# A change to a kernel

A Trainium2 kernel in raw Bass. Each change is traced through the code before it is run; then its result is given, and at the end why.

## The inputs

From the reference program:

~~~python
D_MODEL = 1024
BATCH = 1
SEQ = 512
DEPTH = 1
N_META = 16
GLA_H = 4
GLA_DK = D_MODEL // 2 // GLA_H
GLA_DV = D_MODEL // GLA_H
GLA_LR = 16
GLA_TAU = 16.0
GLA_CHUNK = 64
DSA_H = 16
DSA_DH = D_MODEL // DSA_H
DSA_Q_LORA = D_MODEL // 4
DSA_KV_LAT = D_MODEL // 8
IDX_H = 8
IDX_D = 64
TOPK_MAX = 256
QBLK = 128
ML_H = 4
ML_DK = D_MODEL // 2 // ML_H
ML_DV = D_MODEL // ML_H
ML_CONV = 4
ML_CHUNK = 64
T5_BUCKETS = 32
T5_MAX_DIST = 128
D_FF = 4 * D_MODEL
EPS = 1e-6
NEG = -1e30
COL_SPLITS = (
    GLA_H * GLA_DK, GLA_H * GLA_DK, GLA_H * GLA_DV, GLA_H * GLA_DV, GLA_LR,
    DSA_Q_LORA, DSA_KV_LAT, IDX_D, IDX_H,
    ML_H * ML_DK, ML_H * ML_DK, ML_H * ML_DV, ML_H * ML_DV, ML_H, ML_H,
    D_MODEL, D_MODEL, D_MODEL,
)
N_COLS = sum(COL_SPLITS)
kernel_name = "hybrid_gla_dsa_mlstm_trunk"
~~~

The reference program's inputs, by name, type and shape:

~~~text
x: float32 [1, 512, 1024]
meta_tokens: float32 [16, 1024]
t5_bias: float32 [32, 16]
g_pre_mix: float32 [1, 1024]
w_in: float32 [1, 1024, 9696]
b_in: float32 [1, 9696]
w_gla_a2: float32 [1, 16, 512]
b_gla_a: float32 [1, 512]
g_gla_head: float32 [1, 256]
w_br_gla: float32 [1, 1024, 1024]
g_dsa_q: float32 [1, 256]
w_dsa_uq: float32 [1, 256, 2048]
w_idx_q: float32 [1, 256, 512]
g_dsa_kv: float32 [1, 128]
w_dsa_uv: float32 [1, 16, 128, 64]
idx_ln_g: float32 [1, 64]
idx_ln_b: float32 [1, 64]
w_br_dsa: float32 [1, 1024, 1024]
ml_conv: float32 [1, 4, 1024]
ml_f_bias: float32 [1, 4]
g_ml_head: float32 [1, 256]
w_br_ml: float32 [1, 1024, 1024]
w_out: float32 [1, 1024, 1024]
g_post_mix: float32 [1, 1024]
g_pre_mlp: float32 [1, 1024]
w_up: float32 [1, 1024, 4096]
w_down: float32 [1, 4096, 1024]
g_post_mlp: float32 [1, 1024]
~~~

## The kernel

This version passes the check below. Parts that the changes do not touch are left out, as marked.

~~~python
import concourse.bass as bass
from concourse import mybir
from contextlib import ExitStack
FP32 = mybir.dt.float32
F32R = mybir.dt.float32r
BF16 = mybir.dt.bfloat16
U32 = mybir.dt.uint32
ACT = mybir.ActivationFunctionType
ALU = mybir.AluOpType
D = 1024
SEQ = 512
META = 16
ALL = META + SEQ
HALF = ALL // 2
P = 128
KT = D // P
QT = SEQ // P
# ... lines 18 to 20 left out
DSA_H = 16
IDX_H = 8
# ... lines 23 to 27 left out
LPITCH = 656
# ... lines 29 to 31 left out
TILE_AT = [0, 112, 240, 368, 496]
TILE_ROWS = [112, 128, 128, 128, META]
TILE_KEYS = [128, 256, 384, 512, ALL]
BIAS_AT = [368, 256, 128, 0]
LEVELS = [64, 32, 16, 8, 4, 2, 1]
# ... lines 37 to 60 left out
COLUMNS = {"gq": C_GQ, "gk": C_GK, "gr": C_GR, "cq": C_CQ, "ckv": C_CKV, "ik": C_IK, "mq": C_MQ, "mk": C_MK,
           "mo": C_MO, "gate": C_GATE}
WIDTHS = {"ik": 64, "ig": 64, "ib": 64}
def row_sources(a, name, count, src):
    if name == "small":
        return [((0, 32 * n), a[src][0:1, c0:c0 + 32]) for n, c0 in enumerate(SMALL)]
    if name == "fb":
        return [((0, 64), a[src][0:1, 0:HEADS])]
    w = WIDTHS.get(name, P)
    if src == "ml_conv":
        return [((8 * k, 0), a[src][0, k:k + 1, :].rearrange("k (t p) -> (k t) p", p=P)) for k in range(4)]
    c0 = COLUMNS.get(name, 0)
    part = a[src][0, c0:c0 + count * w].rearrange("(t p) -> t p", p=w)
    if w == 64:
        return [((0, 0), part), ((0, 64), part)]
    return [((0, 0), part)]
# ... lines 77 to 83 stand in the diff
        self.kind, self.m, self.kt, self.both, self.rhs, self.off, self.width = kind, m, kt, both, rhs, off, width
def plan():
    chunks, tiles = [], {}
    state = {"done": 0, "slot": 0, "freed": [0, 0]}
    def tile(name, use, new=0, kind="F", **k):
        t = Tile(kind, **k)
        t.chunks = list(use)
# ... lines 91 to 101 left out
    def chunk(src, c0, ncol, kt=KT, k0=0, twice=False):
        chunks.append(dict(src=src, c0=c0, n=ncol, kt=kt, k0=k0, twice=twice, end=None))
        return len(chunks) - 1
    def feature(name, src, c0, m=P, kt=KT, both=False, twice=False, rhs="x"):
# ... lines 106 to 120 left out
    chunks.append(dict(src="w_in", c0=None, n=P, kt=KT, k0=0, twice=False, end=None))
    tile("small", [len(chunks) - 1], 1, both=True)
# ... lines 123 to 126 left out
    for m in range(4):
        tile(f"iq{m}", [c], int(m == 3), kind="F", m=P, kt=2, both=False, rhs="cq", off=m * P, width=512)
    latents = {}
    def query(h):
        if h // 4 not in latents:
            latents[h // 4] = chunk("w_dsa_uq", h // 4 * 512, 512, 2)
        tile(f"uq{h}", [latents[h // 4]], int(h % 4 == 3), kind="F", m=P, kt=2, both=False, rhs="cq", off=h % 4 * P, width=512)
    def gate(name):
        m = int(name[2:])
        feature(name, "w_in", (C_MO if name[:2] == "mo" else C_GATE + D) + m * P)
# ... lines 137 to 142 stand in the diff
        gate(name)
    for m in range(8):
        feature(f"yb{m}", "w_br_dsa", m * P, rhs="y")
    def gla(h):
        feature(f"gq{h}", "w_in", C_GQ + h * DK)
        feature(f"gk{h}", "w_in", C_GK + h * DK, both=True)
        tile(f"gg{h}", [], 0, kind="G")
    def pairs(name, c0, h):
        for v in range(2):
            feature(f"{name}{2 * h + v}", "w_in", c0 + (2 * h + v) * P)
    def gates(name, c0, m0, m1):
# ... lines 154 to 214 left out
def build(nc, a, line, scratch, rows, out):
    chunks, real, tl = plan()
    ctx = ExitStack()
    with ctx:
        def sb(name, shape, dt=FP32):
            return ctx.enter_context(nc.sbuf_tensor(name, shape, dt))
        def sem(name):
            return ctx.enter_context(nc.semaphore(name))
        def region(offset, specs):
            with ExitStack() as r:
                if offset:
                    r.enter_context(nc.sbuf_tensor(f"below_{specs[0][0]}", [P, offset // 4], FP32))
                return [r.enter_context(nc.sbuf_tensor(n, sh, dt)) for n, sh, dt in specs]
# ... lines 228 to 230 left out
        ident = sb("ident", [P, P])
# ... lines 232 to 240 left out
        small = sb("small", [P, ALL])
# ... lines 242 to 245 left out
        YO = MIXO + KT * SEQ * 4
        LO = YO + DSA_H * SEQ * 4
        PTO = LO + 4 * ALL * 4
        KVO = PTO + (2 * QT + 1) * 2 * P * 4
        xh, xl, mix = region(XO, [("xh", [P, KT, ALL], F32R), ("xl", [P, KT, ALL], F32R), ("mix", [P, KT, SEQ], FP32)])
        rline, oh, t5 = region(MIXO, [("rline", [DSA_H, LPITCH], FP32), ("oh", [BUCKETS, LINE], FP32),
                                      ("t5", [BUCKETS, DSA_H], FP32)])
        (table, L, PT, PTm, kvT, kvn, kvm, keep, low, psm, prec, q4, qlat, S, top8, rl, wi, stage) = region(YO, [
            ("table", [P, DSA_H, SEQ], FP32), ("L", [P, 4, ALL], FP32), ("PT", [P, 2, QT, 2 * P], FP32),
            ("PTm", [META, 2 * P], FP32), ("kvT", [P, ALL], FP32), ("kvn", [P, QT, P], FP32),
            ("kvm", [META, P], FP32), ("keep", [P, QT, ALL], BF16), ("low", [P, 72], FP32), ("psm", [P, 72], FP32),
            ("prec", [P, 72], FP32), ("q4", [P, 2, P], FP32), ("qlat", [P, DSA_H, SEQ], FP32), ("S", [P, QT, ALL], FP32),
# ... lines 258 to 266 stand in the diff
        (qi,) = region(QO, [("qi", [P, 4, SEQ], FP32)])
        rk, ckv, ki, sqk = region(SO, [("rk", [P, ALL], FP32), ("ckv", [P, ALL], FP32), ("ki", [P, ALL], FP32),
                                       ("sqk", [P, ALL], FP32)])
        rq, xc = region(SO + QT * ALL * 4 + 64, [("rq", [P, SEQ], FP32), ("xc", [P, ALL], FP32)])
        X, Xm, gbc, junk, brow, ss = region(QO, [
            ("X", [P, QT, D], FP32), ("Xm", [META, D], FP32), ("gbc", [P, D], FP32), ("junk", [P, D], FP32),
            ("brow", [NROW, P], FP32), ("ss", [P, QT + 1], FP32)])
        mixh, mixl = region(XO, [("mixh", [P, KT, SEQ], F32R), ("mixl", [P, KT, SEQ], F32R)])
        yh, yl = region(YO, [("yh", [P, KT, SEQ], F32R), ("yl", [P, KT, SEQ], F32R)])
        AO = YO + 2 * KT * SEQ * 4
        (sgate, gtmp, vb, qh, kh, vh, vm, AT, ATm, sqo, rso, on, km) = region(AO, [
# ... lines 278 to 312 left out
        PA = [ctx.enter_context(nc.psum_tensor(f"PA{i}", [P, 1024], FP32)) for i in range(2)]
# ... lines 314 to 317 left out
        def two(t, n=P):
# ... lines 319 to 324 left out
        raw_in = [sem(f"raw_in{i}") for i in range(NRAW)]
        hi_done, split_done, gemm_done = sem("hi_done"), sem("split_done"), sem("gemm_done")
        gfree = [sem(f"gfree{i}") for i in range(2)]
        act_c, dve_c, pool_c = sem("act_chain"), sem("dve_chain"), sem("pool_chain")
        row_zero, ld_rows, ld_line = sem("row_zero"), sem("ld_rows"), sem("ld_line")
        ld_x, ld_pre = [sem(f"ld_x{t}") for t in range(QT + 1)], sem("ld_pre")
        masks, f16_ok = sem("masks"), sem("first16_ok")
        col_ps, col_ok, ss_zero, rs_ok, xn_ok = sem("col_ps"), sem("col_ok"), sem("ss_zero"), sem("rs_ok"), sem("xn_ok")
        xt_ps, xh_ok, xl_ok = sem("xt_ps"), sem("xh_ok"), sem("xl_ok")
        line_ps, line_ok, table_in = sem("line_ps"), sem("line_ok"), sem("table_in")
        line_out, line_rep = sem("line_out"), sem("line_rep")
        cqsq, kvsq, xcsq, ssq_ps = sem("cqsq"), sem("kvsq"), sem("xcsq"), sem("ssq_ps")
        rq_ok, rk_ok, xc_ok = sem("rq_ok"), sem("rk_ok"), sem("xc_ok")
        cqs_ok, kvT_ok, kn_ok, kvn_ps, kvn_ok = sem("cqs_ok"), sem("kvT_ok"), sem("kn_ok"), sem("kvn_ps"), sem("kvn_ok")
        hold_out, ld_mo, mo_sig = sem("hold_out"), sem("ld_mo"), sem("mo_sig")
        q4_ok, tail_in, gb_sig = sem("q4_ok"), sem("tail_in"), sem("gb_sig")
# ... lines 341 to 347 stand in the diff
        km_ok, sum_sq, av_ps, av_sq, av_ss, av_rs, on_ok = sem("km_ok"), sem("sum_sq"), sem("av_ps"), sem("av_sq"), sem("av_ss"), sem("av_rs"), sem("on_ok")
        sg_ok, silu_ok, y_ok, gate_ok, mix_ok = sem("sg_ok"), sem("silu_ok"), sem("y_ok"), sem("gate_ok"), sem("mix_ok")
        ld_v, zpad, cv_ok, cs_ok, qk_ok = sem("ld_v"), sem("zpad"), sem("cv_ok"), sem("cs_ok"), sem("qk_ok")
        fa_ok, fl_ok, u_ok, M_ok, uT_ps, uT_ok = sem("fa_ok"), sem("fl_ok"), sem("u_ok"), sem("M_ok"), sem("uT_ps"), sem("uT_ok")
        rows_out, mb_ok, md_ok, em_in, em_ok = sem("rows_out"), sem("mb_ok"), sem("md_ok"), sem("em_in"), sem("em_ok")
        s_ps, w_ok, at_ok, dn_ok, dn_sq = sem("s_ps"), sem("w_ok"), sem("at_ok"), sem("dn_ok"), sem("dn_sq")
        ms_ok, ms_d, M_one = sem("ms_ok"), sem("ms_d"), sem("M_one")
        ld_h, ld_g, tok_done, o_ss, h_ok, n_ok = sem("ld_h"), sem("ld_g"), sem("tok_done"), sem("o_ss"), sem("h_ok"), sem("n_ok")
        nt_ps, nh_ok, nl_ok = sem("nt_ps"), sem("nh_ok"), sem("nl_ok")
        U_ok, uh_ok, ul_ok, fin, out_done = sem("U_ok"), sem("uh_ok"), sem("ul_ok"), sem("fin"), sem("out_done")
# ... lines 358 to 364 stand in the diff
            return max(g + 1 - 2 * NHEADS2, 0)
        def pt_a_after(g):
            return g + 1 + (g == TAIL)
        def pairs_of(t, g):
            return t.rearrange("p (s n) -> p s n", s=2)[:, :, 0:TILE_ROWS[g // NHEADS2]]
        @block.sync
        def _(sp):
            for t in range(QT):
                sp.dma_start(X[:, t, :], a["x"][0, t * P:(t + 1) * P, :]).then_inc(ld_x[t], 16)
                if t == 0:
                    sp.dma_start(gbc[:, :], a["g_pre_mix"].broadcast_to([P, D])).then_inc(ld_pre, 16)
            sp.dma_start(Xm[:, :], a["meta_tokens"]).then_inc(ld_x[QT], 16)
            for c in real:
                if c["r"] == NRAW:
                    sp.wait_ge(row_zero, 1)
# ... lines 380 to 387 left out
                if c["r"] >= NRAW:
                    sp.wait_ge(split_done, c["r"] - NRAW + 1)
                if c["r"] == 4:
                    sp.wait_ge(line_ok, 1)
                    sp.dma_start(line, rline[:, 0:LINE]).then_inc(line_out, 16)
                if c["r"] == 6:
                    sp.wait_ge(line_out, 16)
                    sp.dma_start(scratch[:, :, 0:LINE], line.unsqueeze(0).broadcast_to([P, DSA_H, LINE])).then_inc(line_rep, 16)
                if c["r"] == 14:
# ... lines 397 to 402 stand in the diff
                                     a["w_in"][0, :, c0:c0 + 32].rearrange("(k p) n -> p k n", p=P)).then_inc(raw_in[c["raw"]], 16)
                    continue
                src = a[c["src"]][0, c["k0"] * P:(c["k0"] + c["kt"]) * P, c["c0"]:c["c0"] + c["n"]]
                src = src.rearrange("(k p) n -> p k n", p=P)
                w = c["n"] * (2 if c["twice"] else 1)
                dst = wraw[:, c["raw"], 0:c["kt"] * w].rearrange("p (k n) -> p k n", n=w)
                for rep in range(w // c["n"]):
                    sp.dma_start(dst[:, :, rep * c["n"]:(rep + 1) * c["n"]], src).then_inc(raw_in[c["raw"]], 16)
                if c["src"] == "w_down" and c["c0"] == 0 and c["k0"] == 0:
                    sp.wait_ge(h_ok, 2 * QT)
                    sp.dma_start(gains[:, 0, :], a["g_post_mlp"].broadcast_to([P, D])).then_inc(ld_g, 16)
            for t in range(QT):
                for hf in range(2):
                    sp.wait_ge(fin, 2 * t + hf + 1)
                    sp.dma_start(out[0, t * P:(t + 1) * P, hf * SEQ:(hf + 1) * SEQ],
                                 hres[:, t, hf * SEQ:(hf + 1) * SEQ]).then_inc(out_done, 16)
            sp.wait_ge(out_done, 16 * 2 * QT)
        @block.gpsimd
        def _(pool):
            nc.gpsimd.memset(ident[:, :], 0.0).then_inc(pool_c, 1)
# ... lines 423 to 432 left out
            nc.gpsimd.tensor_copy(identb[:, :], ident[:, :]).then_inc(masks, 1)
            nc.gpsimd.tensor_scalar(later_big[:, :], later_neg[:, :], -1.0, 1.0, ALU.mult, ALU.mult).then_inc(masks, 1)
            nc.gpsimd.memset(lm[:, :, :], 1.0).then_inc(pool_c, 1)
            pool.wait_ge(pool_c, 7)
            for l, B in enumerate(LEVELS):
# ... lines 438 to 441 left out
            for l, B in enumerate(LEVELS):
                v = lm[:, l, :].rearrange("p (n b) -> p n b", b=B)
                nc.gpsimd.affine_select(out=v, in_=v, compare_op=ALU.is_ge, fill=0.0, base=B - 1,
                                        pattern=[[2 * B, 64 // B], [0, B]], channel_multiplier=-1).then_inc(masks, 1)
            nc.gpsimd.tensor_copy(sel[:, :].rearrange("p (h q) -> p h q", q=META),
                                  ident[0:META, 0:META].unsqueeze(1).broadcast_to([META, IDX_H, META])).then_inc(masks, 1)
            pool.wait_ge(masks, 3 + len(LEVELS))
# ... lines 449 to 457 stand in the diff
                nc.gpsimd.tensor_scalar(hi, src, 1.0, 1.0, ALU.mult, ALU.mult).then_inc(hi_done, 1)
                pool.wait_ge(hi_done, c["r"] + 1)
                for at in range(0, n, PIECE):
                    to = min(at + PIECE, n)
                    part = nc.gpsimd.tensor_tensor(lo[:, at:to], src[:, at:to], hi[:, at:to].bitcast(FP32), ALU.subtract)
                part.then_inc(split_done, 1)
        @block.scalar
        def _(act):
# ... lines 466 to 472 left out
            def inv_root(t, src, width, wait=False, add=True):
# ... lines 474 to 479 left out
            def whole(name):
                act.wait_ge(gfree[tl[name].slot], tl[name].freed)
# ... lines 482 to 491 left out
            def input_high(t):
                if t == QT:
                    act.wait_ge(xt_ps, KT + 1)
                    nc.scalar.activation(xh[:, :, 0:META], GP[1][:, 0:KT * META].rearrange("p (k m) -> p k m", m=META),
                                         ACT.Copy).then_inc(xh_ok, 1)
                    act.wait_ge(xh_ok, KT + 1)
                    nc.scalar.activation(xm[:, :, 0:META], xh[:, :, 0:META].bitcast(FP32), ACT.Copy).then_inc(xh_ok, 1)
                    return
                for hf in range(2):
                    act.wait_ge(xt_ps, 2 * t + hf + 1)
                    nc.scalar.activation(xh[:, 4 * hf:4 * hf + 4, META + t * P:META + (t + 1) * P],
                                         bank(2 * (t % 2) + hf).rearrange("p (f n) -> p f n", n=P), ACT.Copy).then_inc(xh_ok, 1)
            input_norm(0)
            for t in range(1, QT):
                input_norm(t)
                input_high(t - 1)
                if t == 3:
                    act.wait_ge(line_ps, 1)
                    nc.scalar.activation(rline[:, 0:LINE], GP[0][0:DSA_H, 0:LINE], ACT.Copy, scale=-1.0).then_inc(line_ok, 1)
# ... lines 511 to 515 left out
            def gate_b(m):
                nc.scalar.activation(mix[:, m, :], ready(f"gb{m}")[:, 0:SEQ], ACT.Identity, bias=cc("gate", 8 + m)).then_inc(gfree[tl[f"gb{m}"].slot], 1)
            for k in range(2):
                nc.scalar.activation(cq[:, k, :], ready(f"cq{k}")[:, 0:SEQ], ACT.Identity, bias=cc("cq", k)).then_inc(gfree[tl[f"cq{k}"].slot], 1)
# ... lines 520 to 522 left out
            nc.scalar.activation(two(ki), halves(ready("ik")), ACT.Identity, bias=cc("ik")).then_inc(gfree[tl["ik"].slot], 1)
            act.wait_ge(ssq_ps, 1)
            inv_root(rq[:, :], PA[0][:, 0:SEQ], 2 * P).then_inc(rq_ok, 1)
            nc.scalar.activation(two(small), halves(ready("small")), ACT.Identity, bias=cc("small")).then_inc(gfree[tl["small"].slot], 1)
            act.wait_ge(xc_ok, 1)
            nc.scalar.activation(sqk[:, :], xc[:, :], ACT.Square).then_inc(xcsq, 1)
            nc.scalar.activation(two(ckv), halves(ready("ckv")), ACT.Identity, bias=cc("ckv")).then_inc(gfree[tl["ckv"].slot], 1)
            act.wait_ge(ssq_ps, 3)
            inv_root(two(rk), halves(PA[1]), P).then_inc(rk_ok, 1)
            whole("ckv")
# ... lines 533 to 535 left out
            inv_root(two(rk), halves(PA[1]), P).then_inc(rk_ok, 1)
            act.wait_ge(line_out, 16)
            gate_b(0)
            gate_b(1)
            act.wait_ge(kvn_ps, 1)
            nc.scalar.activation(kvn[:, :, :], PA[0][:, 0:QT * P].rearrange("p (t c) -> p t c", t=QT), ACT.Copy).then_inc(kvn_ok, 1)
# ... lines 542 to 549 stand in the diff
                nc.scalar.activation(stage[:, :], ready(f"mo{m}")[:, 0:SEQ], ACT.Identity, bias=cc("mo", m)).then_inc(gfree[tl[f"mo{m}"].slot], 1)
            def hold_away(m):
                whole(f"mo{m}")
                act.dma_start(hold[m], stage[:, :]).then_inc(hold_out, 16)
            def query(h):
# ... lines 555 to 561 stand in the diff
                    act.wait_ge(sc_acc, v - 1)
# ... lines 563 to 572 stand in the diff
                whole(f"uq{h}")
            nc.scalar.activation(q4[:, :, :].rearrange("p s (h q) -> p (s h) q", q=META), qlat[:, :, TILE_AT[QT]:SEQ],
                                 ACT.Copy).then_inc(q4_ok, 1)
            def exps(v):
                i = v // DSA_H
                r, w = TILE_ROWS[i] if i < QT else P, TILE_KEYS[i]
                act.wait_ge(lg_mn, v + 1)
                nc.scalar.activation(Ls(v)[0:r, 0:w], Ls(v)[0:r, 0:w], ACT.Exp, bias=low[0:r, v:v + 1], scale=-1.0,
# ... lines 581 to 583 left out
            for g in range(GROUPS):
# ... lines 585 to 588 left out
                if i == 0:
                    nc.scalar.activation(pairs_of(PT[:, g % 2, 0, :], g), pairs_of(PA[1][:, 0:2 * P], g), ACT.Copy).then_inc(pt_a, 1)
                else:
                    nc.scalar.activation(PT[:, g % 2, 0:2, :], PA[1][:, 0:4 * P].rearrange("p (j n) -> p j n", j=2),
                                         ACT.Copy).then_inc(pt_a, 1)
                if g == TAIL:
                    nc.scalar.activation(PTm[:, :], GP[1][0:META, SEQ:SEQ + 2 * P], ACT.Copy).then_inc(pt_a, 1)
# ... lines 596 to 598 left out
                if g % 2 and g // 2 < len(GROUP_FILL):
                    name = GROUP_FILL[g // 2]
                    gate_b(int(name[2:])) if name[:2] == "gb" else hold_in(int(name[2:]))
                if g % 2 == 0 and 0 < g // 2 <= len(GROUP_FILL) and GROUP_FILL[g // 2 - 1][:2] == "mo":
                    hold_away(int(GROUP_FILL[g // 2 - 1][2:]))
                act.wait_ge(pv_ps, g + 1)
                if g < TAIL:
                    nc.scalar.activation(qlat[:, h:h + 2, TILE_AT[i]:TILE_AT[i + 1]], pairs_of(GP[g % 2][:, SEQ:SEQ + 2 * P], g),
                                         ACT.Copy).then_inc(ol_ev, 1)
# ... lines 608 to 623 stand in the diff
            for m in range(KT):
                whole(f"gb{m}")
                nc.scalar.activation(mix[:, m, :], mix[:, m, :], ACT.Sigmoid).then_inc(gb_sig, 1)
            lnexp()
            act.wait_ge(yl_b, KT)
            act.dma_start(a2[32:32 + META, :], a["w_gla_a2"][0]).then_inc(ld_a, 16)
            act.dma_start(vb[:, :], a["b_in"][0:1, C_GV:C_GV + D].broadcast_to([P, D])).then_inc(ld_a, 16)
            def gate_of(h):
# ... lines 632 to 635 left out
                nc.scalar.activation(two(gch), halves(ps), ACT.Abs, bias=cc("a2", h)).then_inc(gg_a, 1)
# ... lines 637 to 639 left out
            def level(h, l):
                k = len(LEVELS) * h + l
                act.wait_ge(lv_w, k + 1)
                nc.scalar.activation(E[:, :], E[:, :], ACT.Exp, scale=1.0 / 16.0).then_inc(lv_e, 1)
            def off(h):
# ... lines 645 to 648 left out
                nc.scalar.activation(QQ[:, :], g0[:, META:ALL], ACT.Exp, scale=1.0 / 16.0).then_inc(od_e, 1)
                nc.scalar.activation(gf[:, :], g0[:, META - 1::P], ACT.Exp, scale=1.0 / 16.0).then_inc(od_e, 1)
                seq(nc.scalar.activation(gt[:, :], g0[:, META - 1::P], ACT.Copy, scale=1.0 / 16.0))
                nc.scalar.activation(KHt[:, 0:META], g0[:, 0:META], ACT.Exp, bias=gt[:, 0:1], scale=-1.0 / 16.0).then_inc(od_e, 1)
                for j in range(3):
                    nc.scalar.activation(KHt[:, META + j * P:META + (j + 1) * P], g0[:, META + j * P:META + (j + 1) * P],
                                         ACT.Exp, bias=gt[:, j + 1:j + 2], scale=-1.0 / 16.0).then_inc(od_e, 1)
            def off_out(h):
                if h:
                    act.wait_ge(av_ps, h)
                for q, j in enumerate([2, 1, 0]):
                    act.wait_ge(od_ps, 4 * h + q + 1)
                    w = SEQ - P * (j + 1)
                    nc.scalar.activation(AT[:, j, P:P + w], bank(q)[:, 0:w], ACT.Copy).then_inc(od_ev, 1)
                act.wait_ge(od_ps, 4 * h + 4)
                nc.scalar.activation(ATm[:, :], bank(3)[0:2 * META, :], ACT.Copy).then_inc(od_ev, 1)
# ... lines 665 to 668 left out
            def raw(h, v):
# ... lines 670 to 673 left out
                nc.scalar.activation(gtmp[:, v, :], ps[:, 0:SEQ], ACT.Identity, bias=cc("gr", m)).then_inc(gfree[tl[f"gr{m}"].slot], 1)
# ... lines 675 to 681 left out
            def gate_in(name, at, m):
                ps = ready(f"{name}{m}")
                nc.scalar.activation(gate_store(m), ps[:, 0:SEQ], ACT.Identity, bias=cc("gate", at + m)).then_inc(gfree[tl[f"{name}{m}"].slot], 1)
# ... lines 685 to 689 left out
            def high_parts(base, h):
                for v in range(2):
                    m = 2 * h + v
                    act.wait_ge(y_ok, base + m + 1)
                    nc.scalar.activation(yh[:, m, :], on[:, v, :], ACT.Copy).then_inc(ms_ok, 1)
# ... lines 695 to 775 left out
            def decay(h, j):
# ... lines 777 to 779 left out
                if j < QT - 1:
                    nc.scalar.activation(Wd[:, j % 2, P:SEQ - j * P], Mb[:, (j + 1) * P:SEQ], ACT.Exp, bias=uT[:, j, h:h + 1],
                                         scale=-1.0).then_inc(w_ok, 1)
# ... lines 783 to 901 left out
        def _(dve):
# ... lines 903 to 911 left out
            def whole(name):
                dve.wait_ge(gfree[tl[name].slot], tl[name].freed)
            def twice(out_, meta, signal):
                nc.vector.tensor_copy(out_.rearrange("p (a b) -> p a b", a=2),
                                      meta.unsqueeze(1).broadcast_to([meta.shape[0], 2, META])).then_inc(signal, 1)
            tt, ts, stt = nc.vector.tensor_tensor, nc.vector.tensor_scalar, nc.vector.scalar_tensor_tensor
# ... lines 918 to 925 left out
            def input_scaled(t):
                dve.wait_ge(rs_ok, t + 1)
                dve.wait_ge(ld_x[t], 16)
                if t == QT:
                    stt(Xm[:, :], Xm[:, :], ss[0:META, QT:QT + 1], gbc[0:META, :], ALU.mult, ALU.mult).then_inc(xn_ok, 1)
                else:
                    stt(X[:, t, :], X[:, t, :], ss[:, t:t + 1], gbc[:, :], ALU.mult, ALU.mult).then_inc(xn_ok, 1)
# ... lines 933 to 953 left out
            nc.vector.tensor_copy(col[:, :], PA[1][:, 0:NROW]).then_inc(col_ok, 1)
            dve.wait_ge(col_ok, 1)
            dve.wait_ge(rq_ok, 1)
            for k in range(2):
                seq(stt(cq[:, k, :], cq[:, k, :], cc("dq", k), rq[:, :], ALU.mult, ALU.mult))
# ... lines 959 to 961 left out
            whole("ik")
            stt(two(xc), halves(PA[0]), -1.0 / P, two(ki), ALU.mult, ALU.add).then_inc(xc_ok, 1)
            dve.wait_ge(rk_ok, 1)
            dve.wait_ge(xc_ok, 1)
            seq(stt(kn[:, :], xc[:, :], cc("ig"), rk[:, :], ALU.mult, ALU.mult))
# ... lines 967 to 973 stand in the diff
                sc = S[0:n_, i - 1, 0:w]
                for r in rounds:
                    if r == 0:
                        seq(tt(S[0:n_, i - 1, own], S[0:n_, i - 1, own], later_neg[0:n_, META:META + n_], ALU.add))
                    if r < TOPK // 8:
                        seq(nc.vector.max(top8[0:n_, :], sc))
                        seq(nc.vector.match_replace(sc, top8[0:n_, :], sc, MARK))
# ... lines 981 to 989 stand in the diff
                if h == 0:
                    ts(S[0:n_, i - 1, 0:w], rl[0:n_, v % 2, 0:w], wi[0:n_, i - 1, h:h + 1], None, ALU.mult).then_inc(sc_acc, 1)
                else:
                    dve.wait_ge(sc_acc, v)
                    stt(S[0:n_, i - 1, 0:w], rl[0:n_, v % 2, 0:w], wi[0:n_, i - 1, h:h + 1], S[0:n_, i - 1, 0:w],
                        ALU.mult, ALU.add).then_inc(sc_acc, 1)
                if v >= IDX_H:
# ... lines 997 to 1007 stand in the diff
                if v >= 6:
                    dve.wait_ge(pt_ps, v // 2 - 2)
                if i < QT:
                    r, w = TILE_ROWS[i], TILE_KEYS[i]
                    lg, bias = bank(v % 2)[0:r, 0:w], table[0:r, h, BIAS_AT[i]:BIAS_AT[i] + w]
                else:
                    dve.wait_ge(tail_in, 16 * DSA_H)
                    r, w = P, ALL
                    lg, bias = PA[0][:, 0:w], table4[:, h, :]
                nc.vector.tensor_tensor_reduce(out=Ls(v)[0:r, 0:w], in0=lg, in1=bias, scale=1.0, scalar=3e38, op0=ALU.add,
                                               op1=ALU.min, accum_out=low[0:r, v:v + 1]).then_inc(lg_mn, 1)
            def normalised(g):
# ... lines 1020 to 1023 left out
                for v in (2 * g, 2 * g + 1):
                    ts(Ls(v)[0:r, 0:w], Ls(v)[0:r, 0:w], prec[0:r, v:v + 1], None, ALU.mult).then_inc(p_nrm, 1)
# ... lines 1026 to 1028 left out
            for g in range(GROUPS):
# ... lines 1030 to 1032 left out
                if i >= 2:
# ... lines 1034 to 1036 left out
                    nc.vector.tensor_copy(PT[:, g % 2, 2:2 + n_, :],
                                          PA[1][:, SEQ:SEQ + n_ * 2 * P].rearrange("p (j n) -> p j n", j=n_)).then_inc(pt_d, 1)
# ... lines 1039 to 1043 left out
            for m in range(KT):
                dve.wait_ge(yh_b, m + 1)
                tt(yl[:, m, :], PA[m % 2][:, 0:SEQ], yh[:, m, :].bitcast(FP32), ALU.subtract).then_inc(yl_b, 1)
            for m in range(KT):
                dve.wait_ge(gb_sig, m + 1)
                tt(mix[:, m, :], mix[:, m, :], ready(f"yb{m}")[:, 0:SEQ], ALU.mult).then_inc(gfree[tl[f"yb{m}"].slot], 1)
# ... lines 1050 to 1054 left out
            def values(name, h, part):
                if part < 2:
                    t = tl[f"{name}{h}{'AB'[part]}"]
                    ps = ready(f"{name}{h}{'AB'[part]}")
                    tt(vh[:, h % 2, 2 * part:2 * part + 2, :], ps[:, 0:2 * DV].rearrange("p (t n) -> p t n", t=2),
                       vb[:, h * DV:(h + 1) * DV].unsqueeze(1).broadcast_to([P, 2, DV]), ALU.add).then_inc(gfree[t.slot], 1)
# ... lines 1061 to 1063 left out
                stt(vm[:, h % 2, :], vb[0:2 * META, h * DV:(h + 1) * DV], first16[:, :], ps[0:2 * META, 0:DV], ALU.mult, ALU.add).then_inc(gfree[tl[f"{name}{h}M"].slot], 1)
            def q_in(h):
                ts(qh[:, h % 2, :], ready(f"gq{h}")[:, 0:SEQ], cc("gq", h), DK ** -0.5, ALU.add, ALU.mult).then_inc(gfree[tl[f"gq{h}"].slot], 1)
            def k_in(h):
                ts(two(kh[:, h % 2, :]), halves(ready(f"gk{h}")), cc("gk", h), None, ALU.add).then_inc(gfree[tl[f"gk{h}"].slot], 1)
            def forget(h):
# ... lines 1070 to 1072 left out
                ts(two(g0), halves(ps), cc("a2", h), 0.0, ALU.add, ALU.min).then_inc(gfree[tl[f"gg{h}"].slot], 1)
# ... lines 1074 to 1376 left out
        def _(pe):
            mm = nc.tensor.matmul
            def rhs(kind, k):
                if kind == "x":
                    return xh[:, k, META:ALL], xl[:, k, META:ALL]
                h_, l_ = {"cq": (cqh, cql), "y": (yh, yl), "n": (nh, nl)}[kind]
                return h_[:, k, :], l_[:, k, :]
            def gemm(name, part=None):
                t = tl[name]
                if part != 1:
                    if t.need:
                        pe.wait_ge(gfree[t.slot], t.need)
                    for c in t.chunks:
                        pe.wait_ge(split_done, chunks[c]["r"] + 1)
                ps = GP[t.slot]
                if t.kind == "F":
                    s0 = chunks[t.chunks[0]]["hl"]
                    for k in (range(t.kt) if part is None else range(part * t.kt // 2, (part + 1) * t.kt // 2)):
                        w = slice(k * t.width + t.off, k * t.width + t.off + t.m)
                        ah, al = rhs(t.rhs, k)
                        for p_, (wt, av, hx) in enumerate([(whi, ah, xh), (whi, al, xl), (wlo, ah, xh)]):
                            st, sp_ = (k == 0 and p_ == 0), (k == t.kt - 1 and p_ == 2)
                            if t.both:
                                for b in range(2):
                                    ins = mm(ps[0:t.m, b * SEQ:b * SEQ + HALF], wt[:, s0, w],
                                             hx[:, k, b * HALF:(b + 1) * HALF], start=st, stop=sp_)
                            else:
                                ins = mm(ps[0:t.m, 0:SEQ], wt[:, s0, w], av, start=st, stop=sp_)
                elif t.kind in ("V", "VM"):
                    s0 = chunks[t.chunks[0]]["hl"]
                    if t.kind == "VM":
                        for k in range(KT):
                            w = slice(k * P, (k + 1) * P)
                            mm(ps[0:2 * META, 0:DV], xm[:, k, :], whi[:, s0:s0 + 2, w], start=(k == 0), stop=False)
                            ins = mm(ps[0:2 * META, 0:DV], xm[:, k, :], wlo[:, s0:s0 + 2, w], start=False, stop=(k == KT - 1))
                    tokens = [] if t.kind == "VM" else [0, 1] if part is None else [part]
                    for i in tokens:
                        tok = slice(META + (t.off + i) * P, META + (t.off + i + 1) * P)
                        o_ = ps[:, i * DV:(i + 1) * DV]
                        for k in range(KT):
                            for p_, (at_, wt) in enumerate([(xh, whi), (xh, wlo), (xl, whi)]):
                                ins = mm(o_, at_[:, k, tok], wt[:, s0:s0 + 2, k * P:(k + 1) * P],
                                         start=(k == 0 and p_ == 0), stop=(k == KT - 1 and p_ == 2))
                else:
                    h = int(name[2:])
                    for b in range(2):
                        ins = mm(ps[:, b * SEQ:b * SEQ + HALF], a2[32:32 + META, h * DK:(h + 1) * DK],
                                 small[32:32 + META, b * HALF:(b + 1) * HALF],
                                 start=True, stop=True)
                if part != 0:
                    ins.then_inc(gemm_done, 1)
# ... lines 1428 to 1444 left out
            pe.wait_ge(masks, 1)
# ... lines 1446 to 1458 left out
            def evacuated(*names):
                for nm in names:
                    pe.wait_ge(gfree[tl[nm].slot], tl[nm].freed)
# ... lines 1462 to 1469 left out
            nc.tensor.transpose(PA[1][:, 0:NROW], brow[:, :], ident[0:NROW, 0:NROW]).then_inc(col_ps, 1)
# ... lines 1471 to 1481 left out
            summed(PA[0], ki)
            gemm("ckv")
            pe.wait_ge(xcsq, 1)
            pe.wait_ge(col_ok, 1)
            summed(PA[1], sqk)
            gemm("gb0")
            pe.wait_ge(kvsq, 1)
            pe.wait_ge(rk_ok, 1)
            summed(PA[1], sqk)
            gemm("gb1")
            pe.wait_ge(kvT_ok, 1)
            pe.wait_ge(xc_ok, 1)
# ... lines 1494 to 1527 stand in the diff
                if i:
                    pe.wait_ge(keep_ok, i)
                if v >= 2:
                    pe.wait_ge(lg_mn, v - (i < QT))
                if i < QT:
                    r, w = TILE_ROWS[i], TILE_KEYS[i]
                    drop = keep[:, i - 1, 0:w] if i else later_big[0:r, 0:w]
                    mm(bank(v % 2)[0:r, 0:w], qlat[:, h, TILE_AT[i]:TILE_AT[i + 1]], kvT[:, 0:w], start=True, stop=False)
                    ins = mm(bank(v % 2)[0:r, 0:w], identb[0:r, 0:r], drop, start=False, stop=True)
                else:
                    pe.wait_ge(q4_ok, 1)
                    for c in (slice(0, SEQ), slice(SEQ, ALL)):
# ... lines 1540 to 1544 left out
            for g in range(GROUPS):
# ... lines 1546 to 1573 left out
                o_ = GP[g % 2][:, SEQ:SEQ + 2 * P]
                if g < TAIL:
                    for j in range(blocks):
                        ins = mm(pairs_of(o_, g), kvn[:, j, :], pairs_of(PT[:, g % 2, j, :], g), start=(j == 0), stop=(j == i))
                else:
                    for j in range(blocks):
# ... lines 1580 to 1592 stand in the diff
            pe.wait_ge(yl_b, KT)
            gemm("yb0", 1)
            for m in range(1, KT):
                gemm(f"yb{m}")
            pe.wait_ge(ld_a, 32)
            def level(h, l):
                k = 8 * h + l
                if l < len(LEVELS):
# ... lines 1601 to 1622 left out
            def squares(k):
                pe.wait_ge(sum_sq, k + 1)
                mm(bank(2), ones[:, :], sqo[:, 0, :], start=True, stop=True).then_inc(av_ss, 1)
            for nm in ("gq0", "gk0", "gg0", "gv0A", "gv0B", "gv0M"):
                gemm(nm)
            for h in range(HEADS):
# ... lines 1629 to 1662 left out
                mm(bank(3)[0:2 * META, :], km[:, h % 2, :], QQ[:, :], start=True, stop=True).then_inc(od_ps, 1)
# ... lines 1664 to 1795 left out
def kernel(**inputs):
# ... lines 1797 to 1809 left out
    scratch = nc.dram_tensor("line_rows", (P, DSA_H, LPITCH), FP32).ap()
# ... lines 1811 to 1815 left out
~~~

## The check

Each version is built for the chip and then run in the instruction-level simulator with its race detector on. The run must end, and the outputs must be finite and agree with the reference within bounds. A version can fail by a data race, a semaphore race, a deadlock, NaN or inf, wrong values, a read of memory that it has not written, or a refusal by the build. The simulator fills memory that was never written with NaN and refuses most reads of bytes that still belong to an earlier tile. The race detector takes semaphore waits and drains, with what follows from them, as order. Queue order serves between TensorE's matmuls and transposes, except in the row-tile case below; on another engine it does not order a compute instruction's write after an earlier compute instruction's read, whatever the distance. It also counts as data races, when nothing orders them, two engines on one PSUM bank and 32-partition quadrant, reads included; two matmuls from different row tiles of one tiling mode into one bank and quadrant; and two Pool instructions in which different Q7 cores both read or both write the same 16 partitions, the cores being counted from each operand's start partition. A wait on an engine's compute instruction covers its earlier compute instructions. Most reads of SBUF or PSUM bytes last written under another tensor's name are refused, padding included.

## Change 1, to the kernel above

~~~diff
--- before.py
+++ after.py
@@ -77,7 +77,8 @@
 NROWDMA = 29
 SMALL = [C_IW, C_GA, C_MI, C_MF]
 SCORE_FILL = {1: ["uq4"], 3: ["uq5"], 5: ["uq6"], 7: ["uq7"], 9: ["uq8", "mo0"], 11: ["uq9"], 13: ["uq10"], 15: ["uq11"],
-              17: ["uq12", "mo1"], 19: ["uq13"], 21: ["uq14"], 23: ["uq15"], 25: ["mo2"], 29: ["mo3"]}
+              17: ["uq12", "mo1"], 19: ["uq13"], 21: ["uq14"], 23: ["uq15", "mo2"]}
+TAIL_FILL = ["mo3"]
 GROUP_FILL = ["gb2", "gb3", "gb4", "gb5", "gb6", "gb7", "mo4", "mo5", "mo6", "mo7"]
 class Tile:
     def __init__(self, kind, m=P, kt=KT, both=False, rhs="x", off=0, width=P):
@@ -137,6 +138,8 @@
     for v in SCORE_FILL:
         for name in SCORE_FILL[v]:
             query(int(name[2:])) if name[:2] == "uq" else gate(name)
+    for name in TAIL_FILL:
+        gate(name)
     for h in range(4):
         query(h)
     for name in GROUP_FILL:
@@ -258,9 +261,10 @@
             ("top8", [P, 8], FP32), ("rl", [P, 2, ALL], FP32), ("wi", [P, QT, IDX_H], FP32), ("stage", [P, SEQ], FP32)])
         hold = nc.dram_tensor("hold", (KT, P, SEQ), FP32).ap()
         (table4,) = region(YO, [("table4", [P, 2, ALL], FP32)])
+        hsel, qmask, wtail, qtail = sb("hsel", [IDX_H, P]), sb("qmask", [P, META]), sb("wtail", [P, META]), sb("qtail", [P, IDX_H // 2 * META])
         QO = KVO + (ALL + QT * P + P) * 4 + QT * ALL * 2 + 3 * 72 * 4 + 2 * P * 4
         SO = QO + DSA_H * SEQ * 4
-        (uvp,) = region(SO, [("uvp", [P, DSA_H, P], FP32)])
+        (uvw,) = region(SO, [("uvw", [P, DSA_H, 64], FP32)])
         (kn,) = region(LO, [("kn", [P, ALL], FP32)])
         cq, sq = region(QO + 4 * SEQ * 4, [("cq", [P, 2, SEQ], FP32), ("sq", [P, 2, SEQ], FP32)])
         cqh, cql = region(PTO, [("cqh", [P, 2, SEQ], F32R), ("cql", [P, 2, SEQ], F32R)])
@@ -341,7 +345,8 @@
         sc_ps, sc_rl, sc_acc, keep_ok = sem("sc_ps"), sem("sc_rl"), sem("sc_acc"), sem("keep_ok")
         lg_ps, lg_mn, p_exp, p_nrm = sem("lg_ps"), sem("lg_mn"), sem("p_exp"), sem("p_nrm")
         pt_ps, pt_a, pt_d, pv_ps, ol_ev = sem("pt_ps"), sem("pt_a"), sem("pt_d"), sem("pv_ps"), sem("ol_ev")
-        uv_zero, ld_uv, uv_ps, yh_b, yl_b = sem("uv_zero"), sem("ld_uv"), sem("uv_ps"), sem("yh_b"), sem("yl_b")
+        ld_uv, uv_ps, yh_b, yl_b = sem("ld_uv"), sem("uv_ps"), sem("yh_b"), sem("yl_b")
+        tail_sel, qtail_ok, wtail_ok, tw_ps, tw_rl, ts_ps, ts_ok = sem("tail_sel"), sem("qtail_ok"), sem("wtail_ok"), sem("tw_ps"), sem("tw_rl"), sem("ts_ps"), sem("ts_ok")
         ld_a, gla_c, gg_a, gg_l, G_ok = sem("ld_a"), sem("gla_consts"), sem("gg_a"), sem("gg_l"), sem("G_ok")
         lv_w, lv_e, lv_qk, lv_ps, lv_sel = sem("lv_w"), sem("lv_e"), sem("lv_qk"), sem("lv_ps"), sem("lv_sel")
         od_e, od_q, od_ps, od_ev = sem("od_e"), sem("od_q"), sem("od_ps"), sem("od_ev")
@@ -358,7 +363,9 @@
         block = ctx.enter_context(nc.Block())
         NHEADS2 = DSA_H // 2
         ROUNDS = TOPK // 8 + 1
+        SCORES = (QT - 1) * IDX_H
         WIO = 960
+        WTO = 704
         GROUPS = QT * NHEADS2 + 1
         TAIL = GROUPS - 1
         def pt_d_after(g):
@@ -397,6 +404,12 @@
                     sp.wait_ge(line_rep, 16)
                     sp.dma_start(table[:, :, :], bass.AP(tensor=scratch.tensor, offset=P - 1 + META,
                                                          ap=[[DSA_H * LPITCH - 1, P], [LPITCH, DSA_H], [1, SEQ]])).then_inc(table_in, 16)
+                if c is chunks[tl["yb0"].chunks[0]]:
+                    sp.wait_ge(lg_mn, 3 * DSA_H + 3)
+                    for h_ in range(DSA_H):
+                        sp.dma_start(table4[META * (h_ % 8):META * (h_ % 8 + 1), h_ // 8, :],
+                                     bass.AP(tensor=scratch.tensor, offset=h_ * LPITCH + META - 1,
+                                             ap=[[DSA_H * LPITCH - 1, META], [1, ALL]])).then_inc(tail_in, 16)
                 if c["c0"] is None:
                     for n_, c0 in enumerate(SMALL):
                         sp.dma_start(wraw[:, c["raw"], :].rearrange("p (k n) -> p k n", n=P)[:, :, 32 * n_:32 * n_ + 32],
@@ -449,9 +462,6 @@
             for c in real:
                 n = c["kt"] * c["n"] * (2 if c["twice"] else 1)
                 src, hi, lo = wraw[:, c["raw"], 0:n], whi[:, c["hl"], 0:n], wlo[:, c["hl"], 0:n]
-                if c is chunks[tl["yb4"].chunks[0]]:
-                    pool.wait_ge(keep_ok, QT)
-                    nc.gpsimd.memset(uvp[:, :, :], 0.0).then_inc(uv_zero, 1)
                 pool.wait_ge(raw_in[c["raw"]], c["load"])
                 if c["after"]:
                     pool.wait_ge(gemm_done, c["after"])
@@ -542,8 +552,6 @@
             nc.scalar.activation(kvm[:, :], PA[0][0:META, QT * P:(QT + 1) * P], ACT.Copy).then_inc(kvn_ok, 1)
             nc.scalar.activation(wi[:, 0:QT - 1, :], PA[0][:, WIO:WIO + (QT - 1) * IDX_H].rearrange("p (t h) -> p t h", h=IDX_H),
                                  ACT.Copy, scale=IDX_H ** -0.5).then_inc(kvn_ok, 1)
-            nc.scalar.activation(wi[0:META, QT - 1, :], PA[0][0:META, WIO + (QT - 1) * IDX_H:WIO + QT * IDX_H],
-                                 ACT.Copy, scale=IDX_H ** -0.5).then_inc(kvn_ok, 1)
             def hold_in(m):
                 if m:
                     act.wait_ge(hold_out, 16 * m)
@@ -555,7 +563,10 @@
                 nc.scalar.activation(qlat[:, h, :], ready(f"uq{h}")[:, 0:SEQ], ACT.Copy, scale=-float(P) ** -0.5).then_inc(gfree[tl[f"uq{h}"].slot], 1)
             for m in range(4):
                 nc.scalar.activation(qi[:, m, :], ready(f"iq{m}")[:, 0:SEQ], ACT.Copy, scale=0.125).then_inc(gfree[tl[f"iq{m}"].slot], 1)
-            for v in range(QT * IDX_H):
+            for m in range(4):
+                whole(f"iq{m}")
+            nc.scalar.activation(qtail[:, :].rearrange("p (k q) -> p k q", q=META), qi[:, :, TILE_AT[QT]:SEQ], ACT.Copy).then_inc(qtail_ok, 1)
+            for v in range(SCORES):
                 r, w = TILE_ROWS[1 + v // IDX_H], TILE_KEYS[1 + v // IDX_H]
                 act.wait_ge(sc_ps, v + 1)
                 if v >= 2:
@@ -563,10 +574,18 @@
                 nc.scalar.activation(rl[0:r, v % 2, 0:w], PA[v % 2][0:r, 0:w], ACT.Relu).then_inc(sc_rl, 1)
                 for name in SCORE_FILL.get(v, []):
                     query(int(name[2:])) if name[:2] == "uq" else hold_in(int(name[2:]))
-                for name in SCORE_FILL.get(v - 1, []):
+                for name in SCORE_FILL.get(v - 1, []) + (SCORE_FILL.get(v, []) if v == SCORES - 1 else []):
                     if name[:2] == "mo":
                         hold_away(int(name[2:]))
-            act.wait_ge(sc_ps, QT * IDX_H)
+            act.wait_ge(tw_ps, 1)
+            act.wait_ge(sc_acc, SCORES - 1)
+            nc.scalar.activation(rl[:, 0, :], PA[0][:, 0:ALL], ACT.Relu).then_inc(tw_rl, 1)
+            for name in TAIL_FILL:
+                hold_in(int(name[2:]))
+            act.wait_ge(ts_ps, 1)
+            nc.scalar.activation(S[0:META, QT - 1, :], PA[1][0:META, 0:ALL], ACT.Copy).then_inc(ts_ok, 1)
+            for name in TAIL_FILL:
+                hold_away(int(name[2:]))
             for h in range(4):
                 query(h)
             for h in range(DSA_H):
@@ -608,16 +627,9 @@
                 else:
                     nc.scalar.activation(qlat[:, :, TILE_AT[QT]:SEQ], GP[g % 2][:, SEQ:SEQ + 2 * P].rearrange("p (h q) -> p h q", q=META),
                                          ACT.Copy).then_inc(ol_ev, 1)
-                if g == 3 * NHEADS2 + 1:
-                    act.wait_ge(lg_mn, 3 * DSA_H + 3)
-                    for h_ in range(DSA_H):
-                        act.dma_start(table4[META * (h_ % 8):META * (h_ % 8 + 1), h_ // 8, :],
-                                      bass.AP(tensor=scratch.tensor, offset=h_ * LPITCH + META - 1,
-                                              ap=[[DSA_H * LPITCH - 1, META], [1, ALL]])).then_inc(tail_in, 16)
                 if g == TAIL - 2:
-                    act.wait_ge(uv_zero, 1)
-                    act.dma_start(uvp[:, 0::2, 0:64], a["w_dsa_uv"][0, 0::2].rearrange("h c d -> c h d")).then_inc(ld_uv, 16)
-                    act.dma_start(uvp[:, 1::2, 64:P], a["w_dsa_uv"][0, 1::2].rearrange("h c d -> c h d")).then_inc(ld_uv, 16)
+                    act.wait_ge(keep_ok, QT)
+                    act.dma_start(uvw[:, :, :], a["w_dsa_uv"][0].rearrange("h c d -> c h d")).then_inc(ld_uv, 16)
             for m in range(KT):
                 act.wait_ge(uv_ps, m + 1)
                 nc.scalar.activation(yh[:, m, :], PA[m % 2][:, 0:SEQ], ACT.Copy).then_inc(yh_b, 1)
@@ -967,7 +979,15 @@
             ts(kn[:, :], kn[:, :], cc("ib"), None, ALU.add).then_inc(kn_ok, 1)
             dve.wait_ge(rk_ok, 2)
             stt(kvT[:, :], ckv[:, :], cc("dkv"), rk[:, :], ALU.mult, ALU.mult).then_inc(kvT_ok, 1)
-            dve.wait_ge(kvn_ok, 4)
+            dve.wait_ge(masks, 3 + len(LEVELS))
+            nc.vector.tensor_copy(hsel[:, :].rearrange("h (two k q) -> h two k q", two=2, q=META),
+                                  ident[0:IDX_H, 0:IDX_H].rearrange("h (k two) -> h two k", two=2).unsqueeze(3).broadcast_to([IDX_H, 2, IDX_H // 2, META])).then_inc(tail_sel, 1)
+            nc.vector.tensor_reduce(out=qmask[:, :], in_=ident[:, :].rearrange("p (m q) -> p q m", q=META),
+                                    axis=mybir.AxisListType.X, op=ALU.add).then_inc(tail_sel, 1)
+            dve.wait_ge(kvn_ps, 1)
+            dve.wait_ge(tail_sel, 2)
+            stt(wtail[:, :], PA[0][:, WTO:WTO + META], IDX_H ** -0.5, qmask[:, :], ALU.mult, ALU.mult).then_inc(wtail_ok, 1)
+            dve.wait_ge(kvn_ok, 3)
             def topk(i, rounds):
                 n_, w = TILE_ROWS[i], TILE_KEYS[i]
                 own = slice(w - n_, w)
@@ -981,9 +1001,9 @@
                     if r == TOPK // 8:
                         seq(ts(keep[0:n_, i - 1, 0:w], sc, MARK / 2, BIG, ALU.is_gt, ALU.mult))
                         tt(keep[0:n_, i - 1, own], keep[0:n_, i - 1, own], later_big[0:n_, META:META + n_], ALU.max).then_inc(keep_ok, 1)
-            dve.wait_ge(masks, 2)
-            beside = [(1, r) for r in range(ROUNDS)] + [(2, r) for r in range((QT - 1) * IDX_H - ROUNDS)]
-            for v in range(QT * IDX_H):
+            order = [(t, r) for t in range(1, QT + 1) for r in range(ROUNDS)]
+            beside, rest = order[:SCORES - IDX_H], order[SCORES - IDX_H:]
+            for v in range(SCORES):
                 i, h = 1 + v // IDX_H, v % IDX_H
                 n_, w = TILE_ROWS[i], TILE_KEYS[i]
                 dve.wait_ge(sc_rl, v + 1)
@@ -997,11 +1017,11 @@
                     tile_, r = beside[v - IDX_H]
                     dve.wait_ge(sc_acc, tile_ * IDX_H)
                     topk(tile_, [r])
-            dve.wait_ge(sc_acc, QT * IDX_H)
+            dve.wait_ge(sc_acc, SCORES)
+            dve.wait_ge(ts_ok, 1)
             dve.wait_ge(table_in, 16)
-            rest = [(2, r) for r in range((QT - 1) * IDX_H - ROUNDS, ROUNDS)] + [(t, r) for t in (3, 4) for r in range(ROUNDS)]
             def ranked_after(g):
-                return 2 * g if g < 16 else 32 + g - 16
+                return 3 * g if g < 8 else 24 + 2 * (g - 8) if g < 16 else 40 + g - 16
             def logits(v):
                 i, h = v // DSA_H, v % DSA_H
                 dve.wait_ge(lg_ps, v + 1)
@@ -1494,34 +1514,49 @@
             evacuated("small")
             for t in range(QT):
                 nc.tensor.transpose(PA[0][:, t * P:(t + 1) * P], kvT[:, t * P:(t + 1) * P], ident[:, :])
-                n_ = TILE_ROWS[t + 1]
-                nc.tensor.transpose(PA[0][0:n_, WIO + t * IDX_H:WIO + (t + 1) * IDX_H],
-                                    small[0:IDX_H, (t + 1) * P:(t + 1) * P + n_], ident[0:IDX_H, 0:IDX_H])
+                if t < QT - 1:
+                    nc.tensor.transpose(PA[0][:, WIO + t * IDX_H:WIO + (t + 1) * IDX_H],
+                                        small[0:IDX_H, (t + 1) * P:(t + 2) * P], ident[0:IDX_H, 0:IDX_H])
+            pe.wait_ge(tail_sel, 1)
+            mm(PA[0][:, WTO:WTO + META], hsel[:, :], small[0:IDX_H, SEQ:ALL], start=True, stop=True)
             nc.tensor.transpose(PA[0][0:META, QT * P:(QT + 1) * P], kvT[:, QT * P:ALL], ident[:, :]).then_inc(kvn_ps, 1)
             pe.wait_ge(cqs_ok, 1)
             for m in range(4):
                 gemm(f"iq{m}")
             pe.wait_ge(kn_ok, 1)
-            pe.wait_ge(kvn_ok, 4)
+            pe.wait_ge(kvn_ok, 3)
+            pe.wait_ge(wtail_ok, 1)
             pe.wait_ge(rk_ok, 2)
             for m in range(4):
                 evacuated(f"iq{m}")
-            for v in range(QT * IDX_H):
+            for v in range(SCORES):
                 i, h = 1 + v // IDX_H, v % IDX_H
                 n_, w = TILE_ROWS[i], TILE_KEYS[i]
                 if v >= 2:
                     pe.wait_ge(sc_rl, v - 1)
                 r = slice(64 * (h % 2), 64 * (h % 2) + 64)
-                for c0 in range(0, w, SEQ):
-                    ins = mm(PA[v % 2][0:n_, c0:min(c0 + SEQ, w)], qi[r, h // 2, TILE_AT[i]:TILE_AT[i] + n_],
-                             kn[r, c0:min(c0 + SEQ, w)], start=True, stop=True)
-                ins.then_inc(sc_ps, 1)
+                mm(PA[v % 2][0:n_, 0:w], qi[r, h // 2, TILE_AT[i]:TILE_AT[i] + n_],
+                   kn[r, 0:w], start=True, stop=True).then_inc(sc_ps, 1)
                 for name in SCORE_FILL.get(v, []):
                     gemm(name)
+            pe.wait_ge(sc_rl, SCORES - 1)
+            pe.wait_ge(qtail_ok, 1)
+            for c in (slice(0, SEQ), slice(SEQ, ALL)):
+                for s_ in range(2):
+                    r = slice(64 * s_, 64 * s_ + 64)
+                    ins = mm(PA[0][r, c], qtail[r, :], kn[r, c], start=True, stop=True)
+            ins.then_inc(tw_ps, 1)
+            for name in TAIL_FILL:
+                gemm(name)
+            pe.wait_ge(tw_rl, 1)
+            pe.wait_ge(sc_rl, SCORES)
+            for c in (slice(0, SEQ), slice(SEQ, ALL)):
+                ins = mm(PA[1][0:META, c], wtail[:, :], rl[:, 0, c], start=True, stop=True)
+            ins.then_inc(ts_ps, 1)
             for h in range(4):
                 gemm(f"uq{h}")
             evacuated(*[f"uq{h}" for h in range(DSA_H)])
-            pe.wait_ge(sc_rl, QT * IDX_H)
+            pe.wait_ge(ts_ok, 1)
             pe.wait_ge(masks, 3 + len(LEVELS))
             def logits(v):
                 i, h = v // DSA_H, v % DSA_H
@@ -1580,13 +1615,13 @@
                         mm(o_, kvn[:, j, :], PT[:, g % 2, j, :], start=(j == 0), stop=False)
                     ins = mm(o_, kvm[:, :], PTm[:, :], start=False, stop=True)
                 ins.then_inc(pv_ps, 1)
-            pe.wait_ge(ld_uv, 32)
+            pe.wait_ge(ld_uv, 16)
             pe.wait_ge(ol_ev, GROUPS)
             for m in range(KT):
                 if m >= 2:
                     pe.wait_ge(yl_b, m - 1)
                 for s_ in range(2):
-                    ins = mm(PA[m % 2][:, 0:SEQ], uvp[:, 2 * m + s_, :], qlat[:, 2 * m + s_, :], start=(s_ == 0), stop=(s_ == 1))
+                    ins = mm(PA[m % 2][64 * s_:64 * s_ + 64, 0:SEQ], uvw[:, 2 * m + s_, :], qlat[:, 2 * m + s_, :], start=True, stop=True)
                 ins.then_inc(uv_ps, 1)
             pe.wait_ge(yl_b, KT - 2)
             gemm("yb0", 0)
~~~

### Trace

1. The diff, hunk by hunk.
 - SCORE_FILL moves mo2 to trip 23; TAIL_FILL holds mo3; plan() adds that gate.
 - New SBUF tensors hsel [8,128], qmask [128,16], wtail [128,16], qtail [128,64]; uvp becomes uvw [128,16,64].
 - Semaphores: uv_zero goes; tail_sel, qtail_ok, wtail_ok, tw_ps, tw_rl, ts_ps, ts_ok arrive. SCORES = 24, WTO = 704.
 - The table4 loads move from ACT to SP; the Pool memset of uvp goes.
 - ACT: the second `wi` copy goes; qtail copy, 24 score trips, then tail Relu and S copy; uvw load.
 - DVE: hsel, qmask, wtail built before the `kvn_ok` wait; topk schedule changed.
 - PE: fewer `wi` transposes, a matmul into `PA[0][:, 704:720]`, two-stage tail scores, 64-row uv outputs.

2. Head order. In hsel, column two*64 + k*16 + q selects head 2k+two. The tail matmul puts `qtail[r, :]`, column k*16+q, half s_, at row 64*s_+k*16+q, which is head 2k+s_. These agree. Tokens: TILE_AT[4] = 496, plus META gives 512, and `small[0:IDX_H, SEQ:ALL]` starts at 512. qmask is 1 where p%16 == q, so wtail is block-diagonal per query, and `wtail` times `rl` sums heads for each query. The values are right.

3. Do the two tail matmuls from row tiles 0 and 64 collide? Their outputs are partitions 0-63 and 64-127 of PA[0], hence different quadrants; `PA[0][r, c]` closes it.

4. Who reads PA[0] after `kvn_ps`? PA is `[P, 1024]` FP32, 4096 bytes per partition, two banks: columns 0-511 and 512-1023. The writes in the upper bank are the kvm transpose at 512-639, the WTO matmul at 704-719 and the `wi` transposes at 960-983. `kvn_ps` is raised once, by the last transpose, after all of these.
 ACT waits `kvn_ps` 1, then copies `PA[0][:, 0:QT * P]` (lower bank), then `PA[0][0:META, QT * P:(QT + 1) * P]` (upper bank, quadrant 0), then `PA[0][:, WIO:WIO + ...]` (upper bank, all quadrants).
 DVE now runs `dve.wait_ge(kvn_ps, 1)`, `dve.wait_ge(tail_sel, 2)`, then `stt(wtail[:, :], PA[0][:, WTO:WTO + META], ...)`: upper bank, all four quadrants.

5. Is anything ordering the DVE read against those ACT reads? DVE's `dve.wait_ge(kvn_ok, 3)` stands after the stt, so it does not hold the stt behind ACT. `wtail_ok` is waited on only by PE, before the scores; ACT's printed run from `act.wait_ge(kvn_ps, 1)` through the kvn, kvm and `wi` copies has no wait on it. `tail_sel` is DVE's own and says nothing of ACT. Both engines are released by the same increment. The Trainium skill, on the PSUM page, says that a bank is a 2 KiB RAM and that two engines on one bank and quadrant at once collide, reads against reads included, even at disjoint columns. The pair is therefore unordered on every schedule. Before the change, DVE waited `kvn_ok` 4 and read nothing of PA[0] there, so this access is new.

6. Does a shift in PSUM placement save it? All three areas lie within columns 512-983 of one tensor; PA starts on a bank boundary if the tensors are whole 4 KiB pieces, as PA's are. The existing code uses `PA[0][:, c]` split at SEQ for matmuls of 512 columns, each of which must sit in one bank, so the split at column 512 is real.

7. New SBUF tensors. They take 512+64+64+256 = 896 bytes per partition, and are made after some `region` calls. How `region` bases relate to a later `sb` depends on left-out lines and the allocator; no guess is made. hsel, qmask, wtail and qtail are fully written before reading: `tail_sel` 1 for PE, 2 for the stt, `qtail_ok` and `wtail_ok` for PE.

8. The tail chain. The PA[0] matmul waits `sc_rl` 23, covering trip 22, the last user of PA[0]. The Relu into `rl[:, 0, :]` waits `sc_acc` 23, covering trip 22's accumulation. The PA[1] matmul waits `sc_rl` 24. S tile 3 is copied and signalled by `ts_ok`, which DVE waits for before its remaining rounds, and which PE waits for before the logits. mo3's `stage` write goes through `hold_in`'s `hold_out` wait; mo2 is put away after trip 23 by the added SCORES-1 term. No cycle shows.

9. table4 on SP: 2*528*4 = 4224 bytes overlay table heads 0, 1 and part of 2. `lg_mn` 51 covers tile-3 heads 0-2, their last readers. Could SP block something that those logits need? The gates of GROUP_FILL are planned before yb0, so their loads precede the wait; the loop can advance.

10. uvw is written whole by one DMA, so dropping the memset with `uv_zero` leaves no unwritten bytes; `keep_ok` QT frees S beneath it. The two uv matmuls write partitions 0-63 and 64-127 with K = 128, each with start=True; PE's `ld_uv` 16 matches one DMA.

11. topk. 24-8 = 16 rounds run beside the scores. TOPK is left out, but the old `(QT - 1) * IDX_H - ROUNDS` had to be nonnegative and the old list 24 long, which fits ROUNDS = 17; then `rest` has 52 entries, and `ranked_after(28)` = 52. Tile 2 ends at 18 (g = 6), tile 3 at 35 (g = 14), both before their groups.

12. Forecast: the one certain fault is the unordered DVE read of PA[0] column 704 against ACT's reads at 512 and 960 in the same bank and quadrants. It comes early, before any score trip, and the race detector counts reads. The SBUF placement in step 7 is only possible trouble. A data race is expected.

Verdict before the run: it fails with a data race (chance of passing: 6 in 100).

### Result

The version failed with a data race.

~~~text
RaceCondition: Single-core race (core 0)
WRITE(hsel) without proper synchronization with prior op READ(xh) which is PE instruction #270, but this WRITE is only synchronized with PE instructions through #267.
Prior Instruction I-6081 :  PE Matmult out=[dt.float32@GP0_set:[[1024, 128], [1, 512]]] in=[dt.float32r@xh_set+16:[[4224, 128], [1, 512]], dt.float32r@wlo_set+2048:[[4096, 128], [1, 128]]] start_tensor_calc=False stop_tensor_calc=False tile_size=(128, 128) tile_position=(0, 0) 
Current Instruction I-3597 : DVE TensorCopy wait:S[masks]>=10 out=[dt.float32@hsel_set:[[128, 8], [1, 128]]] in=[dt.float32@ident_set:[[128, 8], [1, 2], [2, 4], [0, 16]]]  update:S[tail_sel]++1
~~~

## Trying a fix

The message sets DVE's TensorCopy into hsel (I-3597) against PE's read of xh (I-6081, instruction #270); DVE is synchronized with PE only through #267. The two names share bytes. `region` closes its own stack, so its tensors reserve nothing, and its offset counts from what `ctx` holds. The added `sb` line stands after xh's region, so hsel likely begins at xh's base. Its 896 bytes also shift every later region against the earlier ones. The tensors need permanent space ahead of all regions: beside `small`, which keeps every overlay's relative offset. A wait for xh's readers would leave the overlap. Masked behind it is step 5's fault: the WTO read meets ACT's reads of PA[0]'s upper bank. The wait for `kvn_ok` 3 belongs before that stt.

~~~diff
--- before.py
+++ after.py
@@ -243,4 +243,5 @@
         lm = sb("lm", [P, len(LEVELS), 64])
         small = sb("small", [P, ALL])
+        hsel, qmask, wtail, qtail = sb("hsel", [IDX_H, P]), sb("qmask", [P, META]), sb("wtail", [P, META]), sb("qtail", [P, IDX_H // 2 * META])
         xm = sb("xm", [P, KT, 2 * META], F32R)
         first16 = sb("first16", [2 * META, 1])
@@ -262,5 +263,4 @@
         hold = nc.dram_tensor("hold", (KT, P, SEQ), FP32).ap()
         (table4,) = region(YO, [("table4", [P, 2, ALL], FP32)])
-        hsel, qmask, wtail, qtail = sb("hsel", [IDX_H, P]), sb("qmask", [P, META]), sb("wtail", [P, META]), sb("qtail", [P, IDX_H // 2 * META])
         QO = KVO + (ALL + QT * P + P) * 4 + QT * ALL * 2 + 3 * 72 * 4 + 2 * P * 4
         SO = QO + DSA_H * SEQ * 4
@@ -987,6 +987,6 @@
             dve.wait_ge(kvn_ps, 1)
             dve.wait_ge(tail_sel, 2)
+            dve.wait_ge(kvn_ok, 3)
             stt(wtail[:, :], PA[0][:, WTO:WTO + META], IDX_H ** -0.5, qmask[:, :], ALU.mult, ALU.mult).then_inc(wtail_ok, 1)
-            dve.wait_ge(kvn_ok, 3)
             def topk(i, rounds):
                 n_, w = TILE_ROWS[i], TILE_KEYS[i]
~~~

The four tensors then lie below every region, so hsel shares no byte with xh and all regions use one base again. The regions made before the old line move up by 896 bytes; the base total is left out, so space is a small risk. The moved `kvn_ok` wait puts the stt behind ACT's three copies, which need nothing from it, so no cycle arises. A further fault in the tail chain could still be hidden. Chance of passing: 77 in 100.

The patched version was refused by the build.

~~~text
AssertionError: ran out of SBUF while allocating tensor stage (dt.float32[128, 512]); need 2048B, have 1536B (base=227808, top=229344)
  line 1848, in kernel: build(nc, aps, line, scratch, rows, out)
  line 257, in build: (table, L, PT, PTm, kvT, kvn, kvm, keep, low, psm, prec, q4, qlat, S, top8, rl, wi, stage) = region(YO, [
  line 230, in region: return [r.enter_context(nc.sbuf_tensor(n, sh, dt)) for n, sh, dt in specs]
~~~

### A second try, on top of the first

The first cause is neither confirmed nor refuted, since the build stopped before a run; its patch fell short on space. The base takes 896 more bytes, and `stage`, last in the tallest early region, starts at 227808 under top=229344: 1536 bytes for 2048, 512 too few. So the kernel spares 896 - 512 = 384. Only wtail (64) and qtail (256) live into the tail scores; their 320 fit. hsel (512) and qmask (64) serve only before the scores and can lie in `stage`. Its bytes begin at SO + 12832, above xc's end at SO + 12672. ACT first writes it in trip 9, after `sc_ps` 10; PE by then has read hsel and waited for `wtail_ok`, which follows DVE's read of qmask. Views keep one name.

~~~diff
--- before.py
+++ after.py
@@ -243,5 +243,5 @@
         lm = sb("lm", [P, len(LEVELS), 64])
         small = sb("small", [P, ALL])
-        hsel, qmask, wtail, qtail = sb("hsel", [IDX_H, P]), sb("qmask", [P, META]), sb("wtail", [P, META]), sb("qtail", [P, IDX_H // 2 * META])
+        wtail, qtail = sb("wtail", [P, META]), sb("qtail", [P, IDX_H // 2 * META])
         xm = sb("xm", [P, KT, 2 * META], F32R)
         first16 = sb("first16", [2 * META, 1])
@@ -263,4 +263,5 @@
         hold = nc.dram_tensor("hold", (KT, P, SEQ), FP32).ap()
         (table4,) = region(YO, [("table4", [P, 2, ALL], FP32)])
+        hsel, qmask = stage[0:IDX_H, 0:P], stage[:, P:P + META]
         QO = KVO + (ALL + QT * P + P) * 4 + QT * ALL * 2 + 3 * 72 * 4 + 2 * P * 4
         SO = QO + DSA_H * SEQ * 4
~~~

`stage` now starts at 227808 - 576 = 227232 and has 2112 bytes for its 2048, so the build should fit; later regions end lower than in the version that first built. The views do not touch xh, and waits order them before `stage` is filled. The `kvn_ok` move stays. The risks are a left-out user of those bytes and a fault later in the tail chain, which has not yet been run. Chance of passing: 80 in 100.

The patched version passed the check.

The run confirms that the last version builds and passes; it was not run on a chip. `hsel` and `qmask` now lie in `stage`, `wtail` and `qtail` under all regions, so `xh` is not overwritten: a cure. The first try's place for `hsel` and its room for 896 bytes rested on left-out lines. Its statement that the tensors need permanent space ahead of all regions was too strong: `hsel` and `qmask` do not need it. No run tested the `kvn_ok` hunk alone. It gives up the overlap of the stt with ACT's two upper-bank copies, which the bank rule asks for.

## Why change 1 failed

By the check's rule, a write needs order, from semaphore waits or drains and what follows from them, after an earlier read by another engine of the same bytes. Before the change no printed `sb` call stood after the regions, so no permanent tensor with a printed allocation took their released bytes. A wait alone would not cure it, because later gates such as `mo2` use rhs "x" and would read `xh` with `hsel` values in it. A chip would be harmed by the same overwrite (not run).

The trace in hindsight. The forecast of a data race was right. The cause it rested on was not the reported one: steps 4 to 6 decided it on the `PA[0]` reads. Step 7 is false in "depends on left-out lines": `region` is printed and shows its tensors released, though XO is not printed. Step 12 is false in "the one certain fault" and "only possible trouble": the placement was met first. The PSUM pair was never reported. By the check's bank-and-quadrant rule it is a likely second fault (not run alone); the patched version lacks it, because `kvn_ok` 3 now stands before the stt.

To carry over. When a change adds a plain allocation after helpers that open and release overlay tensors, check which overlay's bytes it receives and whether that tensor is still in use.
